# A change to a kernel

A Trainium2 kernel in raw Bass. Each change is traced through the code before it is run; then its result is given, and at the end why.

## The inputs

From the reference program:

~~~python
D_MODEL = 1024
BATCH = 1
SEQ = 512
DEPTH = 1
N_META = 16
ATT_HEADS = 4
ATT_HEAD_DIM = 64
ATT_V_DIM = 2 * ATT_HEAD_DIM
REC_HEADS = 4
REC_DK = 128
REC_DV = 128
ATT_WIDTH = ATT_HEADS * ATT_V_DIM
REC_WIDTH = REC_HEADS * REC_DV
MIX_WIDTH = ATT_WIDTH + REC_WIDTH
COL_SIZES = (
    ATT_HEADS * 2 * ATT_HEAD_DIM,
    ATT_HEADS * 2 * ATT_HEAD_DIM,
    ATT_WIDTH,
    REC_HEADS * REC_DK,
    REC_HEADS * REC_DK,
    REC_WIDTH,
    REC_WIDTH,
)
IN_COLS = sum(COL_SIZES)
SPLIT_POINTS = tuple(int(v) for v in np.cumsum(COL_SIZES)[:-1])
Q_BLOCK = 128
REC_CHUNK = 64
ROPE_THETA = 10000.0
PEER_HEADS = 8
PEER_QUERY_DIM = 256
N_KEYS = 128
N_EXPERTS = N_KEYS * N_KEYS
PEER_TOPK = 16
PEER_BLOCK = 128
EPS = 1e-6
DEPTH_2 = 4
N_MIXERS = 3
EXPAND = 2
D_INNER = EXPAND * D_MODEL
POOL_WINDOWS = (2, 4, 8, 16)
N_POOL_GROUPS = len(POOL_WINDOWS)
POOL_GROUP = D_INNER // N_POOL_GROUPS
CONV_WIDTH = 3
N_HEADS = 16
QK_NOPE_DIM = 128
QK_ROPE_DIM = 64
Q_LORA_RANK = 384
def setup_inputs(seed=0):
    out = dict(first_inputs(seed))
    for name, value in second_inputs(seed + 1).items():
        if name != "x":
            out[name + "_2"] = value
    return out
def setup_inputs(seed=0):
    import zlib
    import numpy as np
    out = dict(_drawn_inputs(seed))
    spreads = {}
    factors = {'diff_lambda_k2': 4.173,
     'pool_norm_2': 2.777,
     'pool_scale_2': 3.941,
     'conv_norm_2': 2.79,
     'mla_norm_2': 8.0,
     'mla_q_norm_2': 8.0,
     'mla_kv_norm_2': 8.0,
     'final_norm_2': 2.795}
    for name, (base, spread) in spreads.items():
        noise = np.random.default_rng([zlib.crc32(name.encode()), seed]).standard_normal(out[name].shape)
        drawn = base * np.exp(spread * noise) if base else spread * noise
        out[name] = __import__('jax').numpy.asarray(drawn.astype(out[name].dtype))
    for name, factor in factors.items():
        out[name] = (out[name] * factor).astype(out[name].dtype)
    return out
~~~

## The kernel

This version passes the check below. Parts that the changes do not touch are left out, as marked.

~~~python
import math
from contextlib import ExitStack
import numpy as np
import concourse.bass as bass
from concourse import mybir
F32 = mybir.dt.float32
F32R = mybir.dt.float32r
BF16 = mybir.dt.bfloat16
PARTS = 3
BATCH = 8
I32 = mybir.dt.int32
U32 = mybir.dt.uint32
# ... lines 13 to 15 left out
P = 128
D = 1024
KD = D // P
T = 512
TT = T // P
M = 16
TM = T + M
# ... lines 23 to 25 left out
HEADS = 4
# ... lines 27 to 36 left out
QL, KL = 3, 2
# ... lines 38 to 44 left out
RING = 4
# ... lines 46 to 77 left out
TILE_AT, N_TILES = _starts(
    (("ak", 4), ("aq", 4), ("rf", 4), ("av", 5), ("rq", 4), ("ri", 5), ("rg", 4), ("wo", 8), ("wq", 16), ("sk", 16),
     ("hid", KEYS), ("pin0", 32), ("pgrp0", 16), ("pout0", 8), ("cin", 64), ("cout", 8),
     ("mlat", 6), ("mz", 16), ("mqr", 8), ("mhead", 48), ("mout", 8),
     ("pin1", 32), ("pgrp1", 16), ("pout1", 8)), 0)
# ... lines 83 to 99 left out
def _weight_places(tile):
# ... lines 101 to 103 left out
    first = (QL + KL) * i + (QL if x == "k" else 0)
# ... lines 105 to 116 left out
    out, step = {}, 0
    for x in range(RING, len(HEAD_SLABS) + RING):
        step = max(step + 1 if x > RING else 0, step_of.get(HEAD_SLAB_LAST[x - RING], -1) + 1)
# ... lines 120 to 127 left out
    for step, products in at_step.items():
# ... lines 129 to 137 left out
        s0, t0 = SLAB_AT[name], TILE_AT[name]
# ... lines 139 to 167 left out
NORMS = (("mix", 8), ("ffn", 8), ("fin1", 0), ("pool0", 8), ("conv", 8), ("mla", 8), ("qlat", 3), ("kvlat", 2), ("pool1", 8), ("fin2", 8))
NORM_I = {name: i for i, (name, _) in enumerate(NORMS)}
NORM_K = dict(NORMS)
NORM_AT, _ = _starts(NORMS, 0)
STREAMED = ("ffn", "pool0", "conv", "mla", "pool1", "fin2")
AHEAD_OF_NORM = ("mix", "ffn", "pool0", "conv", "mla", "pool1")
RAW_AT, _ = _starts([(name, KD) for name in AHEAD_OF_NORM], 0)
RAW_TILES = dict(mix=4, ffn=6, pool0=4, conv=4, mla=6, pool1=4)
SCALED_AT, _ = _starts([(name, RAW_TILES[name]) for name in AHEAD_OF_NORM], 0)
FIRST_OF = dict(mix="ak", ffn="wq", pool0="pin0", conv="cin", mla="mlat", pool1="pin1")
SPLIT_AT, _ = _starts([(name, n) for name, n in NORMS if name in ("mix", "ffn", "pool0", "conv", "mla", "qlat", "kvlat", "pool1")], 0)
# ... lines 179 to 182 left out
CONST_AT, N_CONST = _starts(
# ... lines 184 to 192 left out
        self.eng, self.sem, self.n, self.i, self.per = eng, sem, 0, None, 0
# ... lines 194 to 197 left out
    def wait(self, n=None):
        self.eng.wait_ge(self.sem, at(self.n if n is None else n, self.i, self.per))
# ... lines 200 to 205 left out
def build(nc, a):
    with ExitStack() as ctx:
        psA = ctx.enter_context(nc.psum_tensor("ring_banks", [P, 4, 512], F32))
        psB = ctx.enter_context(nc.psum_tensor("work_banks", [P, 4, 512], F32))
        psBf = psB[:, :, :].rearrange("p b n -> p (b n)")
        top = [0]
        base = (nc.sbuf_base + 255) // 256 * 256
        place = {}
        def region(name, *shape, dtype=F32):
            size = int(np.prod(shape))
            if size >= T and size % 64 == 0:
                top[0] = (top[0] + 63) // 64 * 64
            place[name] = top[0]
            top[0] += (size + 7) // 8 * 8
            assert top[0] <= COLUMNS, (name, top[0])
            return nc.alloc_sbuf_tensor_at(name, [P, *shape], dtype, offset=base + 4 * place[name])[:]
        def halved(name, over, *shape, at=0):
            return nc.alloc_sbuf_tensor_at(name, [P, *shape], BF16, offset=base + 4 * place[over] + 2 * at)[:]
        def rounded(name, over, *shape):
            return nc.alloc_sbuf_tensor_at(name, [P, *shape], F32R, offset=base + 4 * place[over])[:]
        def sem(name):
            return ctx.enter_context(nc.semaphore(name))
# ... lines 228 to 249 left out
        rot = const[:, CONST_AT["rot"]:CONST_AT["rot"] + P]
# ... lines 251 to 256 left out
        stay = top[0]
        def over(name, column, *shape):
            return nc.alloc_sbuf_tensor_at(name, [P, *shape], F32, offset=base + 4 * column)[:]
# ... lines 260 to 268 left out
        raw = region("raw", HEADS * (TM + T))
        kraw = raw[:, 0:HEADS * TM].rearrange("p (h t) -> p h t", h=HEADS)
        qraw = raw[:, HEADS * TM:].rearrange("p (h t) -> p h t", h=HEADS)
        mixed = raw[:, 0:KD * T].rearrange("p (k t) -> p k t", k=KD)
        mixed_lo = rounded("mixed_lo", "raw", KD, T)
        pairT = mixed[:, HEADS:2 * HEADS, :]
        reset = over("reset", place["ms"], HEADS * TM)
        lev = [region("lev0", HEADS, T), over("lev1", place["ms"], HEADS, T)]
        qd, kd = lev[0], over("kd", place["ms"], HEADS, TM)
# ... lines 278 to 281 left out
        shared = top[0]
        kT = region("kT", HEADS, TM)
        qT = region("qT", HEADS, T)
        ropt = region("ropt", TM)
        cosA = region("cosA", TM)
        sinA = region("sinA", TM)
        av = region("av", TT + 1, T)
        probs = region("probs", 2, TM)
        lgm = over("levels", place["ropt"], GLA_LEVELS + 1, P)
# ... lines 291 to 294 left out
        top[0] = shared
# ... lines 296 to 299 left out
        assert top[0] <= place["av"]
        head_sq = [sq[:, 0, 0:T], sq[:, 1, 0:T], late_sq[:, 0, :], late_sq[:, 1, :]]
        top[0] = stay
        early = [region(f"early{b}", T) for b in range(4)]
        expert = top[0]
        it_, jt_, gt_ = region("slot_row", T), region("slot_column", T), region("slot_gate", T)
        peer = top[0]
        stage = [region(f"stage{b}", KEYS // 4, 4, STAGE) for b in range(2)]
        ones_at = top[0]
# ... lines 309 to 319 left out
        top[0] = ones_at
        vhi = [region("vhi0", 4, D, dtype=F32R)]
        top[0] = peer
# ... lines 323 to 338 left out
        top[0] = expert
# ... lines 340 to 346 left out
        assert top[0] <= ones_at
        top[0] = stay
# ... lines 349 to 354 left out
        rcnt = region("rcnt", 4, M)
        pfew = region("pfew", M)
        ptmp = region("ptmp", T)
        top[0] = stay
# ... lines 359 to 363 left out
        top[0] = stay
        mz = region("mz", KI, T)
        mz_lo = rounded("mz_lo", "mz", KI, T)
        latn = region("latn", QL + KL, T)
        lat_lo = rounded("lat_lo", "latn", QL + KL, T)
        lat = region("lat", QL + KL + 1, T)
        lat_hi = rounded("lat_hi", "lat", QL + KL, T)
        cos2 = region("cos2", T)
        sin2 = region("sin2", T)
        rn = region("rn", T)
        ropek = region("ropek", T)
        qrope = region("qrope", 8, T)
        qh = region("qh", 4, T)
        kh = over("kh", (place["ms"] + 63) // 64 * 64, 4, T)
        vh = [region("vh0", TT, 4, P), over("vh1", place["lat"] + (QL + KL) * T, TT, 4, P)]
        mp = [region("mp0", 2, T), over("mp1", place["sq"], 2, T)]
        posi, ang = sin2, mp[0][:, 1, :]
        mpT = region("mpT", 2, TT, P)
        mmax = region("mmax", 2, 2)
# ... lines 383 to 388 stand in the diff
            def raw(k):
                out = []
                for half in range(2):
                    x, n = half * KD + k, 0
# ... lines 393 to 397 left out
            return raw
        mix_raw = (place["kT"] + 63) // 64 * 64
        raw_mix = nc.alloc_sbuf_tensor_at("raw_mix", [P, 2, KD, TM], F32R, offset=base + 4 * mix_raw)[:]
        raw_x = dict(
            mix=lambda k: [raw_mix[:, half, k, 0:T] for half in range(2)],
            ffn=raw_parts("ffn", (place["lev0"], 2 * KD)),
            pool0=raw_parts("pool0", (place["vhi0"], KD), (place["gbuf"], 4), (place["ge"], 4)),
            conv=raw_parts("conv", (place["y_lo"], KD), (place["y_hi"], KD)),
            mla=raw_parts("mla", (place["cbuf"], 2 * KD)),
            pool1=raw_parts("pool1", (place["pooled_hi"] + 2 * T, KD), (place["zb"] + 2 * T, KD)))
        raw_m = raw_mix[:, :, :, T:TM]
        late = nc.alloc_sbuf_tensor_at("late_tokens", [P, 2, KD, TH + M], F32R, offset=base + 4 * ((place["q_rec"] + 63) // 64 * 64))[:]
# ... lines 410 to 418 left out
        s_tab = sem("tables_loaded")
# ... lines 420 to 438 left out
        out_ = sem("tile_taken")
# ... lines 440 to 445 left out
        roots_in = sem("root_table_in")
        rtr = sem("root_ready")
        xnr = sem("normed_ready")
# ... lines 449 to 458 stand in the diff
        a_s = sem("att_scores")
        a_m = sem("att_max")
        a_p = sem("att_probs")
# ... lines 462 to 543 left out
        def _(sp):
            def load_slab(src, s, j, i=None):
                if s >= RING:
                    step = 0 if i is None else FREED[s] - FREED[s - RING]
# ... lines 548 to 561 stand in the diff
                        if k == 15:
                            sp.wait_ge(done, TILE_AT["mout"] + last + 1)
                        else:
                            sp.wait_ge(m_q, sum(OUT_ORDER[8 * y + 7][1] < 15 for y in range(x - RING + 1)))
                        sp.dma_start(slot[(s0 + x) % RING], src[s0 + x - base].rearrange("p (k m) -> p k m", k=8)).then_inc(loaded[(s0 + x) % RING], 16)
                    return
                s = s0 + RING
                if turns > 1:
                    with sp.Fori(0, turns) as i:
                        for r in range(RING):
                            load_slab(src, s + r, s + r - base, i)
# ... lines 573 to 578 stand in the diff
                sp.dma_start(hT[:, k, :], a["xT"][:, k, :]).then_inc(s_x[k], 16)
                if k == 3:
                    load_slab(a["w1"], 1, 1)
            sp.dma_start(hM, a["metaT"]).then_inc(s_meta, 16)
            for s in (2, 3):
                load_slab(a["w1"], s, s)
            sp.dma_start(const, a["const"]).then_inc(s_in, 16)
            for name, n in _FIRST[1:]:
                layer(name, n)
                if name == "aq":
# ... lines 589 to 595 stand in the diff
                    sp.wait_ge(s_rope, 2 * HEADS)
                    sp.dma_start(lgm, a["levels"]).then_inc(s_tab3, 16)
            for s in range(U_AT, U_AT + RING):
                load_slab(a["u"], s, s - U_AT)
            def next_u(u, i=None):
# ... lines 601 to 606 left out
                dst = a["early"][u] if i is None else a["early"][bass.ds(i * 4 + u, 1)].rearrange("o p t -> (o p) t")
                sp.dma_start(dst, early[u % 4]).then_inc(p_hw[u % 4], 16)
# ... lines 609 to 654 left out
            for s in range(SLAB_AT["pin0"], SLAB_AT["pin0"] + RING):
                load_slab(a["w2"], s, s - N_FIRST - KEYS)
            sp.wait_ge(p_yd, 1)
            sp.dma_start(rcnt, a["counts"]).then_inc(s_tab2, 16)
            for name, n in _SECOND:
                layer(name, n, first=name != "pin0")
                if name == "mlat":
                    sp.wait_ge(done, TILE_AT["cout"] + 8)
                    sp.dma_start(posi.bitcast(I32), a["positions"]).then_inc(s_tab2, 16)
            for k in range(KD):
                sp.wait_ge(xnr, NORM_AT["fin2"] + k + 1)
# ... lines 666 to 668 left out
        def _(pool):
# ... lines 670 to 687 left out
            pool.wait_ge(s_rope, 2 * HEADS)
# ... lines 689 to 702 left out
            split_slabs(SLAB_AT["mlat"], SLAB_AT["pin1"] - SLAB_AT["mlat"])
# ... lines 704 to 706 left out
        def _(pe):
            def norm(name, meta=False):
                n, k0, kn = NORM_I[name], NORM_AT[name], NORM_K[name]
# ... lines 710 to 723 left out
            def spread_tokens(name):
                pe.wait_ge(n_f, STREAMED.index(name) + 1)
                for x in range(2 if name == "pool0" else 1):
                    for c in range(TT):
                        factor = token_rstd[:, x, c:c + 1].to_broadcast([P, P])
                        mm = pe.matmul(psB[:, 2 - x, c * P:(c + 1) * P], factor, ident, start=True, stop=True)
                mm.then_inc(n_sp, 1)
            def sum_heads(first, bank):
                for h in range(HEADS):
                    pe.wait_ge(h_sq, first + h + 1)
# ... lines 734 to 737 left out
            def spread_factor(h, bank):
                for c in range(TT):
                    factor = head_factor[:, h, c:c + 1].to_broadcast([P, P])
# ... lines 741 to 746 left out
            def both_sums(k):
                x = NORM_AT["pool0"] + k
# ... lines 749 to 777 left out
            def in_halves(bank, r, w, first, second, size, k):
                for part, x in ((1, 0), (0, 1), (0, 0)):
                    start, stop = k == 0 and part == 1, k == 7 and part + x == 0
                    pe.matmul(psA[:, bank, 0:TH], w[part], first[x], start=start, stop=stop)
# ... lines 782 to 809 left out
            def project8(name, n, x=(xh, xlo), between=None, fresh=None, done_tiles=0):
                s0, t0 = SLAB_AT[name], TILE_AT[name]
                def tiles(r0, count, i, first=0):
                    for r in range(r0, r0 + count):
                        slab_in(pe, s0 + first + r, i)
                        free_bank(t0 + first + r, i, 4)
# ... lines 816 to 836 left out
                first = 4 if fresh or between else 0
                if n - first >= 4 and (fresh or n > 4):
                    with pe.Fori(0, (n - first) // 4) as i:
                        for r in range(4):
                            tiles(r, 1, i, first)
# ... lines 842 to 852 left out
            def project16(name, x, ready, base=0):
                s0, t0 = SLAB_AT[name], TILE_AT[name]
                with pe.Fori(0, 2) as i:
                    for r in range(4):
                        bank = free_bank(t0 + r, i, 4)
                        for half in range(2):
                            if r == 0:
                                pe.wait_ge(ready, base + 8 * half + 8)
# ... lines 861 to 865 left out
            def tokens_first(name, meta_bank, between):
                s0, t0 = SLAB_AT[name], TILE_AT[name]
                for r in range(4):
                    between(r)
                    slab_in(pe, s0 + r)
                    for t in range(TT + 1):
                        if r == 0 and t < TT:
                            free_bank(t0 + t)
                        bank = psA[:, (t0 + t) % RING, :] if t < TT else psB[0:M, meta_bank, :]
                        for k in (2 * r, 2 * r + 1):
                            w = tuple(v.rearrange("p k m -> p (k m)")[:, k % 2 * 512:k % 2 * 512 + 512] for v in slab(s0 + r))
                            x = pick((xh, xlo), k, slice(t * P, t * P + P)) if t < TT else pick((xmh, xmlo), k)
                            mm = product(pe, bank, x, w, k == 0, k == 7)
                    mm.then_inc(done, 1 if r < 3 else 2)
            pe.wait_ge(s_ones, 1)
            first_tiles_of_all()
# ... lines 882 to 904 stand in the diff
                s0, t = SLAB_AT[name], TILE_AT[name] + r
                if k0 == 0:
                    pe.wait_ge(out_, t)
                bank = psA[:, 0, :]
# ... lines 909 to 923 left out
            def scores(n):
# ... lines 925 to 931 left out
                for k0, k1 in zip(cuts, cuts[1:]):
                    for p in range(2):
                        q = qT[64 * p:64 * p + 64, h, i * P:(i + 1) * P]
                        pe.matmul(psBf[:, 2 * T * p + k0:2 * T * p + k1], q, kT[64 * p:64 * p + 64, h, k0:k1],
# ... lines 936 to 950 left out
            def weigh(n):
# ... lines 952 to 956 left out
                for kb in range(i + 1):
                    pe.matmul(o, av[:, kb, h * P:(h + 1) * P], wT[:, kb, :], start=(kb == 0), stop=False)
                pe.matmul(o, av[0:M, TT, h * P:(h + 1) * P], wT[0:M, TT, :], start=False, stop=True).then_inc(a_o, 1)
# ... lines 960 to 1069 left out
            project8("wq", 16, fresh=(xnr, NORM_AT["ffn"]), done_tiles=6)
# ... lines 1071 to 1124 left out
            def spread(g, gi, first=False):
                b = g % 2
                for r in range(4):
                    pe.wait_ge(p_w, at(4 * g + r + 1, gi, 8))
                    pe.wait_ge(p_vs, at(4 * g + r + 1, gi, 8))
                    for d in range(KD):
                        mm = product(pe, out_bank(d), pick((vhi[b], vlo[b]), r, slice(d * P, (d + 1) * P)),
                                     (ghi[:, b, :, r, :], glo[:, b, r, :]), first and r == 0, False)
# ... lines 1133 to 1145 left out
            spread(0, None, first=True)
# ... lines 1147 to 1152 left out
            def pool_layer(j):
                first_tiles(f"pool{j}")
                project8(f"pin{j}", 32, fresh=(xnr, NORM_AT[f"pool{j}"]), done_tiles=4)
# ... lines 1156 to 1172 left out
            project8("cin", 64, fresh=(xnr, NORM_AT["conv"]), done_tiles=4)
            project16("cout", (yh, yb), c_y)
            first_tiles("mla")
            def norm_keys(r):
# ... lines 1177 to 1190 stand in the diff
                    w = 3 * t + k
                    if w % 8 == 0:
# ... lines 1193 to 1200 stand in the diff
                pe.wait_ge(out_, TILE_AT["mhead"] + max(j - 1, 0))
                parts = _weight_places((x, i))
                for k, (kind, slab_i, column) in enumerate(parts):
                    s = SLAB_AT["mhead"] + HEAD_SLABS.index((kind, slab_i))
                    slab_in(pe, s)
                    if x == "v":
                        w = tuple(v.rearrange("p k m -> p (k m)")[:, k * T:(k + 1) * T] for v in slab(s))
                        mm = product(pe, bank, pick(ln, QL + k, slice(i % TT * P, (i % TT + 1) * P)), w, k == 0, k == KL - 1)
                    else:
                        mm = product(pe, bank, pick(slab(s), column), pick(ln, k + (QL if x == "k" else 0)),
                                     k == 0, k == len(parts) - 1)
                mm.then_inc(done, 1)
            def mla_scores(s):
                p, n = divmod(s, TT)
                keys, here = (n + 1) * P, slice(n * P, (n + 1) * P)
                if n == 0:
                    pe.wait_ge(out_, TILE_AT["mhead"] + HEAD_TILE_N["k", 2 * p + 1] + 1)
                    pe.wait_ge(s_rope, 2 * HEADS + 2 + p)
# ... lines 1219 to 1222 left out
                for e in range(2):
                    rows = slice(64 * e, 64 * e + 64)
                    pe.matmul(psB[:, e, 0:keys], qrope[rows, p, here], ropek[rows, 0:keys], start=False, stop=False)
# ... lines 1226 to 1228 left out
            def mla_turn(s):
# ... lines 1230 to 1233 left out
                else:
                    pe.wait_ge(s_rope, 2 * HEADS + 9)
# ... lines 1236 to 1239 left out
            def mla_weigh(s):
# ... lines 1241 to 1243 left out
                if n == 0 and p % 2 == 0:
                    pe.wait_ge(out_, TILE_AT["mhead"] + HEAD_TILE_N["v", 2 * p + TT - 1] + 1)
# ... lines 1246 to 1252 left out
            def out_product(x):
# ... lines 1254 to 1256 left out
                if k == 0:
                    if r < 2:
                        pe.wait_ge(out_, TILE_AT["mhead"] + len(HEAD_TILES))
# ... lines 1260 to 1265 left out
                mm = product(pe, psA[:, (tout + r) % RING, :], pick(slab(mout + x // 8), x % 8), pick((xx, mz_lo), k, slice(0, T)),
                             k == 0, k == 15)
                if k == 15:
                    mm.then_inc(done, 1)
# ... lines 1270 to 1276 stand in the diff
            for j in range(4, 8):
                head_tile(j)
            for s in range(STEPS):
                p, n = divmod(s, TT)
# ... lines 1281 to 1297 left out
        def _(act):
# ... lines 1299 to 1301 left out
            def lat_squares(name, first):
                act.wait_ge(out_, TILE_AT["mlat"] + first + NORM_K[name])
                for k in range(NORM_K[name]):
                    x = NORM_AT[name] + k
                    act.wait_ge(squ, x - 1)
                    act.activation(sq[:, x % 2, 0:T], lat[:, first + k, :], ACT.Square).then_inc(sqr, 1)
# ... lines 1308 to 1319 left out
            def norm(name, ready=None, during=(), behind=(), takes=None, ahead=()):
                k0, kn = NORM_AT[name], NORM_K[name]
# ... lines 1322 to 1373 left out
            def take_scaled(name, dst, r, func=ACT.Copy):
                act.wait_ge(scl, SCALED_AT[name] + r + 1)
                act.activation(dst, psA[:, (TILE_AT[FIRST_OF[name]] + r) % RING, :], func).then_inc(out_, 1)
            def take(dst, t, i=None, per=0, func=ACT.Copy, rows=P, bank=None):
                act.wait_ge(done, at(t + 1, i, per))
                act.activation(dst, psA[0:rows, t % RING if bank is None else bank, :], func).then_inc(out_, 1)
            def take_key(r):
                act.wait_ge(scl, SCALED_AT["mix"] + r + 1)
                act.activation(kraw[:, r, 0:M], psB[:, r, TH:TH + M], ACT.Copy)
                act.activation(kraw[:, r, M:M + TH], psA[:, r, 0:TH], ACT.Copy)
                act.activation(kraw[:, r, M + TH:TM], psB[:, r, 0:TH], ACT.Copy).then_inc(out_, 1)
# ... lines 1385 to 1391 left out
            for r in range(4):
                take(qraw[:, r, :], TILE_AT["aq"] + r)
                slab_high(SLAB_AT["rf"] + r)
# ... lines 1395 to 1398 left out
            for r in range(4):
                act.wait_ge(done, TILE_AT["rf"] + r + 1)
                act.activation(kk[:, r, 0:TH], psA[:, (TILE_AT["rf"] + r) % RING, 0:TH], ACT.Sigmoid)
                act.activation(kk[:, r, TH:TM], psB[:, r, 0:TH + M], ACT.Sigmoid).then_inc(out_, 1)
                slab_high(SLAB_AT["av"] + r)
# ... lines 1404 to 1407 left out
            act.wait_ge(done, TILE_AT["av"] + TT + 1)
            for t in range(TT):
                act.activation(av[:, t, :], psA[:, (TILE_AT["av"] + t) % RING, :], ACT.Copy).then_inc(out_, 1)
            act.activation(av[0:M, TT, :], psB[0:M, 3, :], ACT.Copy).then_inc(out_, 1)
# ... lines 1412 to 1587 left out
            def pool_layer(j):
                s0 = SLAB_AT[f"pin{j}"]
                t0 = TILE_AT[f"pin{j}"]
                def first(r):
# ... lines 1592 to 1631 left out
            def lat_highs(name, first):
                for k in range(NORM_K[name]):
                    act.wait_ge(xsc, SPLIT_AT[name] + k + 1)
                    act.activation(lat_hi[:, first + k, :], latn[:, first + k, :], ACT.Copy).then_inc(xhi, 1)
# ... lines 1636 to 1649 left out
            act.activation(sin2, sin2, ACT.Sin).then_inc(m_tab, 1)
# ... lines 1651 to 1660 left out
            def take_head(j):
                x, i = HEAD_TILES[j]
                if x == "v" and i >= TT:
                    act.wait_ge(s_rope, 2 * HEADS + 9)
                    act.wait_ge(m_v, max(8 * (i // TT - 1), 1))
                dst = (qh[:, i % 4, :] if x == "q" else kh[:, i % 4, :] if x == "k" else
# ... lines 1667 to 1707 left out
        def _(dve):
# ... lines 1709 to 1721 left out
            def token_newton(name):
# ... lines 1723 to 1729 left out
                return dve.scalar_tensor_tensor(factor, factor, 1.5, root, ALU.add, ALU.mult)
            def token_factors(name):
                first = int(name == "pool0")
                if first:
                    dve.wait_ge(squ, NORM_AT["pool0"] + KD)
                    sums_at = psB[:, 0, 0:2 * TT].rearrange("p (c x) -> p x c", x=2)
                else:
                    dve.wait_ge(tot, STREAMED.index(name) + (name == "ffn"))
                    sums_at = psB[:, 3, 0:TT].unsqueeze(1)
                dve.tensor_scalar(token_ms[:, first, :], sums_at[:, 0, :], 1.0 / D, EPS, ALU.mult, ALU.add).then_inc(msr, 1)
                if name == "pool0":
# ... lines 1741 to 1747 left out
                    dve.tensor_scalar(mean, mean, EPS, None, ALU.add).then_inc(msr, 1)
# ... lines 1749 to 1755 left out
                if name in FIRST_OF:
                    step(dve.tensor_copy(rstd[:, 0:T], psB[:, 2, :]))
                    if first:
# ... lines 1759 to 1768 left out
            def norm(name, src, dst, g, meta=False, width=D):
                k0, kn = NORM_AT[name], NORM_K[name]
# ... lines 1771 to 1773 left out
                else:
                    dve.wait_ge(squ, k0 + kn)
                    w = T
                    if meta:
                        w = TM
                        dve.tensor_scalar(ms[:, T:TM], psB[:, 2, 0:M], 1.0 / width, EPS, ALU.mult, ALU.add)
                    dve.tensor_scalar(ms[:, 0:T], psB[:, 3, :], 1.0 / width, EPS, ALU.mult, ALU.add).then_inc(msr, 1)
                    newton(name, rstd[:, 0:w], w)
                    factor = rstd[:, 0:T]
                if NORM_I[name]:
                    dve.wait_ge(xnr, k0)
                wide = name in SPLIT_AT
                def lo(k):
                    dve.wait_ge(xhi, SPLIT_AT[name] + k + 1)
                    if name.endswith("lat"):
                        x = k + QL * (name == "kvlat")
# ... lines 1790 to 1792 left out
                    dve.tensor_tensor(low, full, high.bitcast(F32), ALU.subtract).then_inc(xnr, 1)
                for k in range(kn):
# ... lines 1795 to 1798 left out
                    if name in STREAMED and wide and k >= banks:
                        dve.wait_ge(xnr, k0 + k - banks + 1)
                    dve.scalar_tensor_tensor(dst(k), src(k), g(k), factor, ALU.mult, ALU.mult).then_inc(xsc if wide else xnr, 1)
# ... lines 1802 to 1814 left out
            def factor_of_heads(n, bank):
                dve.wait_ge(h_su, n)
                sums_of = psB[:, bank, 0:HEADS * TT].rearrange("p (h c) -> p h c", c=TT)
                dve.tensor_scalar(head_ms, sums_of, 1.0 / P, EPS, ALU.mult, ALU.add).then_inc(h_ms, 1)
# ... lines 1819 to 1823 left out
                dve.scalar_tensor_tensor(head_factor, head_factor, 1.5, head_root, ALU.add, ALU.mult).then_inc(h_f, 1)
# ... lines 1825 to 1833 left out
            def add_square(name, k):
                x = NORM_AT[name] + k
# ... lines 1836 to 1838 left out
                ins = dve.tensor_tensor(total, total, square, ALU.add) if k else dve.tensor_copy(total, square)
                ins.then_inc(squ, 1)
            def add_tiles(name, then, upto=0):
                s0, t0 = SLAB_AT[name], TILE_AT[name]
                for k in range(KD):
                    dve.wait_ge(done, t0 + k + 1)
                    dve.tensor_tensor(hT[:, k, :], hT[:, k, :], psA[:, (t0 + k) % RING, :], ALU.add).then_inc(out_, 1)
# ... lines 1846 to 1877 left out
            dve.tensor_reduce(lamc[:, 0:2], lamp, AX_X, ALU.add).then_inc(s_lam, 1)
# ... lines 1879 to 1881 left out
            step(dve.reciprocal(lamc[:, 6:8], lamc[:, 6:8]))
            step.wait()
            step(dve.tensor_tensor(lamc[:, 2:4], lamc[:, 2:4], lamc[:, 6:8], ALU.mult))
            step.wait()
# ... lines 1886 to 1914 stand in the diff
                pair = psBf.rearrange("p (a n) -> p a n", a=2)[:, :, 0:keys]
                dve.wait_ge(a_s, n + 1)
                if n and i == 0:
                    dve.wait_ge(a_c, n)
# ... lines 1919 to 1936 left out
            def sums():
# ... lines 1938 to 1940 left out
                dve.tensor_tensor_scan(cflat, reset, cflat, 0.0, ALU.mult, ALU.add).then_inc(g_cs, 1)
            def key_difference():
                creal = cum[:, :, 0:T].rearrange("p h (c t) -> p h c t", t=P)
                last = creal[:, :, :, P - 1:P].to_broadcast([P, HEADS, TT, P])
                step(dve.tensor_tensor(kd[:, :, 0:T].rearrange("p h (c t) -> p h c t", t=P), last, creal, ALU.subtract))
                dve.tensor_tensor(kd[:, :, T:TM], cum[:, :, TM - 1:TM].to_broadcast([P, HEADS, M]), cum[:, :, T:TM],
# ... lines 1947 to 1950 left out
            def difference(lv):
                half = P >> (lv + 1)
                lo, hi = halves(cum[:, :, 0:T], half)
                mid = lo[:, :, :, half - 1:half].to_broadcast([P, HEADS, T // (2 * half), half])
# ... lines 1955 to 1963 left out
            def pairs_of(lv):
                half = P >> (lv + 1)
                late = lgm[:, lv, :].bitcast(U32).rearrange("p (b t) -> p b t", t=2 * half)[:, :, half:2 * half]
                for pair in range(2):
# ... lines 1968 to 1970 left out
                    dst = pairT[:, 2 * pair:2 * pair + 2, :].rearrange("p h (c b t) -> p (h c) b t", c=TT, t=2 * half)
                    dve.copy_predicated(dst[:, :, :, half:2 * half],
                                        late.unsqueeze(1).to_broadcast([P, 2 * TT, P // (2 * half), half]),
                                        psA[:, 1 + pair, :].rearrange("p (x b t) -> p x b t", x=2 * TT, t=half)).then_inc(g_c, 1)
            def diagonal(heads):
                mask = lgm[:, GLA_LEVELS, :].bitcast(U32).unsqueeze(1).to_broadcast([P, TT, P])
# ... lines 1977 to 2012 left out
            for n in range(1, TT):
                dve.wait_ge(g_u, n + 1)
                dve.wait_ge(g_s, n)
                for h in range(HEADS):
                    ins = dve.scalar_tensor_tensor(state[:, n, h, :], state[:, n - 1, h, :], el[:, h, n - 1:n],
                                                   psB[:, n, h * P:(h + 1) * P], ALU.mult, ALU.add)
# ... lines 2019 to 2050 left out
            def best16(rows):
                first, cut, second = [], [], []
                for row, rest, best, where in rows:
                    first.append(step(dve.max(best[:, 0:8], row)))
                for x, (row, rest, best, where) in enumerate(rows):
                    step.wait(first[x])
                    cut.append(step(dve.match_replace(rest, best[:, 0:8], row, -3e38)))
                for row, rest, best, where in rows:
                    step(dve.max_index(where[:, 0:8], best[:, 0:8], row))
                for x, (row, rest, best, where) in enumerate(rows):
                    step.wait(cut[x])
                    second.append(step(dve.max(best[:, 8:16], rest)))
                for x, (row, rest, best, where) in enumerate(rows):
# ... lines 2064 to 2124 left out
            def onehots(t0, i):
                every = iota16.unsqueeze(1).to_broadcast([P, BATCH, P])
                low = 0
                for x in range(2 * STAGE // BATCH):
                    token, b = t0 + BATCH * x, BATCH * (x % 2)
                    c = slice(token, token + BATCH) if i is None else bass.ds(i * 2 * STAGE + token, BATCH)
                    def row(v):
# ... lines 2132 to 2173 left out
            for d in range(KD):
                dve.wait_ge(p_yd, d + 1)
                bank = psA[:, d, :] if d < 4 else psB[:, d - 4, :]
                dve.tensor_tensor(hT[:, d, :], hT[:, d, :], bank, ALU.add).then_inc(p_ya, 1)
                dve.wait_ge(p_ya, d + 1)
                raw_split("pool0", d)
            def pool_layer(j):
# ... lines 2181 to 2187 left out
                def pool_tile(g, m, i):
# ... lines 2189 to 2191 left out
                    u = src = upad[:, m % 2, :]
                    for x in range(g + 1):
                        dst = win[x % 2]
                        step(dve.tensor_tensor(dst[:, M:TM], src[:, M:TM], src[:, M - (1 << x):TM - (1 << x)], ALU.add))
                        step.wait()
                        src = dst
                    low, high = ((v[:, m, :] if i is None else v[:, bass.ds(i * 2 + m, 1), :].rearrange("p o n -> p (o n)"))
                                 for v in (pooled, pooledh))
                    step(dve.scalar_tensor_tensor(ptmp, src[:, M:TM], 1.0 / WINDOWS[g], u[:, M:TM], ALU.mult, ALU.subtract))
                    step(dve.tensor_tensor(pfew, src[:, M:2 * M], rcnt[:, g, :], ALU.mult))
                    step.wait()
                    dve.tensor_tensor(ptmp[:, 0:M], pfew, u[:, M:2 * M], ALU.subtract).then_inc(u_f, 1)
# ... lines 2204 to 2253 left out
            def conv_tile(m, i):
# ... lines 2255 to 2263 left out
                step(dve.scalar_tensor_tensor(cacc[:, 1, :], chpad[:, 1:T + 1], conv_w(1, m, i), cacc[:, 0, :], ALU.mult, ALU.add))
                step.wait()
                step(dve.scalar_tensor_tensor(cacc[:, 0, :], chpad[:, 2:T + 2], conv_w(2, m, i), cacc[:, 1, :], ALU.mult, ALU.add))
# ... lines 2267 to 2289 left out
            add_tiles("cout", "mla", SLAB_AT["mlat"])
            dve.wait_ge(out_, TILE_AT["cout"] + 8)
            norm_stream("mla")
            norm("qlat", lambda k: lat[:, k, :], lambda k: latn[:, k, :], lambda k: pcol("qlat", k), width=QL * P)
            norm("kvlat", lambda k: lat[:, QL + k, :], lambda k: latn[:, QL + k, :], lambda k: pcol("kvlat", k), width=KL * P)
# ... lines 2295 to 2305 left out
            for dst, quarter in ((sin2, 0.0), (cos2, 0.25)):
                step(dve.tensor_scalar(rn, ang, 1.0 / turn, quarter, ALU.mult, ALU.add))
                step.wait()
                step(dve.tensor_scalar(rn, rn, magic, None, ALU.add))
                step.wait()
                step(dve.tensor_scalar(rn, rn, magic, None, ALU.subtract))
                step.wait()
                src = ang
                for c in (c1, c2, c3):
                    step(dve.scalar_tensor_tensor(dst, rn, -c, src, ALU.mult, ALU.add))
                    step.wait()
                    src = dst
                step(dve.tensor_scalar(dst, dst, quarter * turn, None, ALU.add))
                step.wait()
                dve.tensor_scalar(dst, dst, 3.1415925, -3.1415925, ALU.min, ALU.max).then_inc(m_ang, 1)
            dve.wait_ge(m_tab, 2)
            sign = const[:, CONST_AT["sign"]:CONST_AT["sign"] + 1]
# ... lines 2323 to 2333 stand in the diff
            def mla_max(s):
                keys, x = (s % TT + 1) * P, s % 2
                dve.wait_ge(m_s, s + 1)
                step(dve.tensor_reduce(mmax[:, x, :], psB[:, 0:2, 0:keys], AX_X, ALU.max))
# ... lines 2338 to 2382 left out
def _constants():
    p = np.arange(P)
    rot = np.zeros((P, P), np.float32)
    rot[p // 64 * 64 + (p % 64 + 32) % 64, p] = 1.0
# ... lines 2387 to 2390 left out
    const = np.concatenate([np.eye(P, dtype=np.float32), rot, causal, iota, freq[p % 32][:, None], sign[:, None]], axis=1)
# ... lines 2392 to 2405 left out
    return dict(const=f(const), cosA=f(cos, dtype=np.float32), sinA=f(sin, dtype=np.float32), levels=f(levels),
                reset=f(reset), counts=f(counts))
def _layout(x):
# ... lines 2409 to 2411 left out
    for name, c in zip(("aq", "ak", "av", "rq", "rf", "ri", "rg"), range(0, 7 * 512, 512)):
        part[name] = w_in[:, c:c + 512]
    rows = {n: part[n].reshape(4, 2, P, 512).transpose(0, 2, 1, 3).reshape(4, P, SLAB) for n in ("av", "ri")}
    sub = x["peer_subkeys"][0].reshape(2, 8, KEYS, P).transpose(0, 3, 1, 2).reshape(2, P, SLAB)
    w1 = np.concatenate([rows[n] if n in rows else _slabs(_tiles(part[n])) for n in ("ak", "aq", "rf", "av", "rq", "ri", "rg")] +
# ... lines 2417 to 2429 left out
    qup = x["mla_w_q_up_2"][0].reshape(QL * P, MLA_HEADS, 192)
    kvup = x["mla_w_kv_up_2"][0].reshape(KL * P, MLA_HEADS, 256)
    tiles = np.concatenate([v[:, h, 0:P].reshape(-1, P, P) for h in range(MLA_HEADS) for v in (qup, kvup)])
    parts = {("w", i): tiles[8 * i:8 * i + 8].transpose(1, 0, 2).reshape(P, SLAB) for i in range(MLA_HEADS * (QL + KL) // 8)}
    for i in range(MLA_HEADS // 4):
        parts["v", i] = kvup[:, 4 * i:4 * i + 4, P:].reshape(KL, P, T).transpose(1, 0, 2).reshape(P, SLAB)
    heads = [parts[x] for x in HEAD_SLABS]
    wo = _tiles(x["mla_w_out_2"][0])
    mla = [_slabs(_tiles(np.concatenate([w[:, 0:640], kr, kr], axis=1))), _slabs(_tiles(w[:, 704:])),
           _slabs(_tiles(qup[:, :, P:].reshape(QL * P, MLA_HEADS * 64))), np.stack(heads),
# ... lines 2440 to 2453 left out
def kernel(**inputs):
# ... lines 2455 to 2460 left out
    a["early"] = nc.dram_tensor("early", (KEYS, P, T), F32, kind="Internal").ap()
# ... lines 2462 to 2465 left out
~~~

## The check

Each version is built for the chip and then run in the instruction-level simulator with its race detector on. The run must end, and the outputs must be finite and agree with the reference within bounds. A version can fail by a data race, a semaphore race, a deadlock, NaN or inf, wrong values, a read of memory that it has not written, or a refusal by the build. The simulator fills memory that was never written with NaN and refuses most reads of bytes that still belong to an earlier tile. The race detector takes semaphore waits and drains, with what follows from them, as order. Queue order serves between TensorE's matmuls and transposes, except in the row-tile case below; on another engine it does not order a compute instruction's write after an earlier compute instruction's read, whatever the distance. It also counts as data races, when nothing orders them, two engines on one PSUM bank and 32-partition quadrant, reads included; two matmuls from different row tiles of one tiling mode into one bank and quadrant; and two Pool instructions in which different Q7 cores both read or both write the same 16 partitions, the cores being counted from each operand's start partition. A wait on an engine's compute instruction covers its earlier compute instructions. Most reads of SBUF or PSUM bytes last written under another tensor's name are refused, padding included.

## Change 1, to the kernel above

~~~diff
--- before.py
+++ after.py
@@ -383,6 +383,10 @@
         mneg = region("mneg", 2, 2)
         msum = region("msum", 2, 2)
         mrec = region("mrec", 2, 2)
+        swapped = [region("swapped0", T)]
+        assert top[0] <= place["rcnt"]
+        top[0] = place["pfew"]
+        swapped += [region(f"swapped{x}", T) for x in range(1, 3)]
         def raw_parts(name, *columns):
             parts = [nc.alloc_sbuf_tensor_at(f"raw_{name}{i}", [P, n, T], F32R, offset=base + 4 * column)[:]
                      for i, (column, n) in enumerate(columns)]
@@ -449,10 +453,9 @@
         own = sem("vector_steps")
         s_lam = sem("lambda_sums")
         s_lame = sem("lambda_exps")
-        s_perm = sem("rotated")
+        s_swapped = [sem(f"swapped{x}_landed") for x in range(3)]
         s_rope = sem("roped")
-        s_mrot = sem("meta_rotated")
-        s_mrope = sem("meta_roped")
+        s_turned = [sem(f"turned{j}_landed") for j in range(2 * HEADS)]
         s_cst = sem("first_rope_ready")
         s_f = sem("f_ready")
         s_g = sem("log_f_ready")
@@ -548,14 +551,28 @@
                     sp.wait_ge(done, at(FREED[s - RING], i, step))
                 piece = src[j] if i is None else src[bass.ds(i * RING + j, 1)].rearrange("o p n -> p (o n)")
                 sp.dma_start(slot[s % RING], piece.rearrange("p (k m) -> p k m", k=8)).then_inc(loaded[s % RING], 16)
+            def swap_halves(t):
+                x = lat[:, QL + KL, :] if t < 0 else qrope[:, t, :]
+                dst = swapped[(t + 1) % 3]
+                sp.wait_ge(out_, TILE_AT["mlat"] + 6 if t < 0 else TILE_AT["mqr"] + t + 1)
+                if t >= 2:
+                    sp.wait_ge(s_rope, 2 * HEADS + t - 1)
+                for row in range(0, P, 32):
+                    sp.dma_start(dst[row:row + 32], x[row ^ 32:(row ^ 32) + 32]).then_inc(s_swapped[(t + 1) % 3], 16)
             def layer(name, n, first=True):
                 s0 = SLAB_AT[name]
                 src, base = (a["w1"], 0) if s0 < N_FIRST else (a["w2"], N_FIRST + KEYS)
                 turns = (n - RING) // RING if name != "mhead" else 0
-                for s in range(s0, s0 + min(n, RING) if first else s0):
+                for s in range(s0, s0 + (1 if name == "mhead" else min(n, RING)) if first else s0):
                     load_slab(src, s, s - base)
                 if n <= RING:
                     return
+                if name == "mhead":
+                    for x in range(RING):
+                        for t in ((-1, 0, 1), (2, 3, 4), (5, 6), (7,))[x]:
+                            swap_halves(t)
+                        if x + 1 < RING:
+                            load_slab(src, s0 + x + 1, s0 + x + 1 - base)
                 if name == "mout":
                     for x in range(RING, n):
                         last, k = OUT_ORDER[8 * (x - RING) + 7]
@@ -573,6 +590,11 @@
                     s += turns * RING
                 for s in range(s, s0 + n):
                     load_slab(src, s, s - base)
+            def turn_halves(j):
+                x, dst = (kraw[:, j, :], kT[:, j, :]) if j < HEADS else (qraw[:, j - HEADS, :], qT[:, j - HEADS, :])
+                sp.wait_ge(out_, j + 1)
+                for row in range(0, P, 32):
+                    sp.dma_start(dst[row:row + 32], x[row ^ 32:(row ^ 32) + 32]).then_inc(s_turned[j], 16)
             load_slab(a["w1"], 0, 0)
             sp.dma_start(par, a["par"]).then_inc(s_par, 16)
             for k in range(KD):
@@ -589,7 +611,11 @@
                     sp.wait_ge(done, TILE_AT["ak"] + 4)
                     sp.dma_start(cosA, a["cosA"]).then_inc(s_tab, 16)
                     sp.dma_start(sinA, a["sinA"]).then_inc(s_tab, 16)
+                    for j in range(HEADS):
+                        turn_halves(j)
                 if name == "rf":
+                    for j in range(HEADS, 2 * HEADS):
+                        turn_halves(j)
                     sp.wait_ge(xm_l, 1)
                     sp.dma_start(reset, a["reset"]).then_inc(s_tab3, 16)
                 if name == "rq":
@@ -882,23 +908,7 @@
             project8("aq", 4, fresh=(xnr, 0))
             pe.wait_ge(s_in, 16)
             project_with_meta("rf")
-            def rotate(j):
-                pe.wait_ge(out_, j + 1)
-                if j >= 2:
-                    pe.wait_ge(s_rope, j - 1)
-                src = kraw[:, j, M:TM] if j < HEADS else qraw[:, j - HEADS, :]
-                pe.matmul(psB[:, j % 2, :], rot, src, start=True, stop=True).then_inc(s_perm, 1)
-            def rotate_some(r):
-                if r == 1:
-                    pe.wait_ge(out_, TILE_AT["rf"] + 4)
-                    for h in range(HEADS):
-                        mm = pe.matmul(psB[:, 2, h * M:(h + 1) * M], rot, kraw[:, h, 0:M], start=True, stop=True)
-                    mm.then_inc(s_mrot, 1)
-                for j in ((), (0, 1), (2, 3, 4), (5, 6))[r]:
-                    rotate(j)
-            tokens_first("av", 3, rotate_some)
-            rotate(7)
-            pe.wait_ge(s_mrope, 1)
+            tokens_first("av", 3, lambda r: None)
             pe.wait_ge(s_rope, 2 * HEADS)
             pe.wait_ge(out_, TILE_AT["av"] + TT + 1)
             def filler(name, r, k0, k1):
@@ -1177,14 +1187,7 @@
                 if r == 0:
                     norm("kvlat")
             project8("mz", 16, between=norm_keys, fresh=(xnr, NORM_AT["mla"]))
-            pe.wait_ge(out_, TILE_AT["mlat"] + 6)
-            pe.wait_ge(xnr, NORM_AT["kvlat"] + KL)
-            pe.matmul(psB[:, 2, :], rot, lat[:, QL + KL, :], start=True, stop=True).then_inc(s_perm, 1)
             s0, t0 = SLAB_AT["mqr"], TILE_AT["mqr"]
-            def rotate_queries(t):
-                pe.wait_ge(out_, t0 + t + 1)
-                pe.wait_ge(s_rope, 2 * HEADS + max(t, 1))
-                pe.matmul(psB[:, 2 + (t + 1) % 2, :], rot, qrope[:, t, :], start=True, stop=True).then_inc(s_perm, 1)
             for t in range(8):
                 bank = free_bank(t0 + t)
                 for k in range(QL):
@@ -1193,8 +1196,6 @@
                         slab_in(pe, s0 + w // 8)
                     mm = product(pe, bank, pick(slab(s0 + w // 8), w % 8), pick((lat_hi, lat_lo), k), k == 0, k == QL - 1)
                 mm.then_inc(done, 1)
-                if t:
-                    rotate_queries(t - 1)
             def head_tile(j):
                 ln, (x, i) = (lat_hi, lat_lo), HEAD_TILES[j]
                 bank = psA[:, j % 2, :]
@@ -1270,7 +1271,6 @@
                 elif x % 8 == 7:
                     mm.then_inc(m_q, 1)
             head_tile(0)
-            rotate_queries(7)
             for j in range(1, 4):
                 head_tile(j)
             mla_scores(0)
@@ -1886,29 +1886,21 @@
             step(dve.scalar_tensor_tensor(lamc[:, 4:5], lamc[:, 2:3], LAM_INIT, lamc[:, 3:4], ALU.add, ALU.subtract))
             step(dve.tensor_scalar(lamc[:, 5:6], pcol("att"), 1.0 - LAM_INIT, None, ALU.mult))
             dve.wait_ge(s_lame, 2)
+            dve.wait_ge(s_tab, 32)
+            for j in range(2 * HEADS):
+                dve.wait_ge(s_turned[j], 64)
+                if j:
+                    dve.wait_ge(s_rope, j)
+                x, dst, w = (kraw[:, j, :], kT[:, j, :], TM) if j < HEADS else (qraw[:, j - HEADS, :], qT[:, j - HEADS, :], T)
+                step(dve.tensor_tensor(dst, dst, sinA[:, TM - w:TM], ALU.mult))
+                step(dve.tensor_tensor(ropt[:, 0:w], x, cosA[:, TM - w:TM], ALU.mult))
+                step.wait()
+                dve.tensor_tensor(dst, dst, ropt[:, 0:w], ALU.add).then_inc(s_rope, 1)
             dve.wait_ge(out_, TILE_AT["rf"] + 4)
             for h in range(HEADS):
                 step(dve.tensor_scalar(cum[:, h, :], kk[:, h, :], lb[:, 1, h:h + 1], lb[:, 0, h:h + 1], ALU.mult, ALU.add))
             step.wait()
             dve.tensor_scalar(kk, cum, -1.0, 1.0, ALU.mult, ALU.add).then_inc(s_f, 1)
-            dve.wait_ge(s_tab, 32)
-            dve.wait_ge(s_mrot, 1)
-            kmeta, rmeta = kraw[:, :, 0:M], ropt[:, 0:HEADS * M].rearrange("p (h m) -> p h m", h=HEADS)
-            cmeta, smeta = (v[:, 0:M].unsqueeze(1).to_broadcast([P, HEADS, M]) for v in (cosA, sinA))
-            step(dve.tensor_tensor(rmeta, psB[:, 2, 0:HEADS * M].rearrange("p (h m) -> p h m", h=HEADS), smeta, ALU.mult))
-            step(dve.tensor_tensor(kT[:, :, 0:M], kmeta, cmeta, ALU.mult))
-            step.wait()
-            dve.tensor_tensor(kT[:, :, 0:M], kT[:, :, 0:M], rmeta, ALU.add).then_inc(s_mrope, 1)
-            dve.wait_ge(s_mrope, 1)
-            for j in range(2 * HEADS):
-                dve.wait_ge(s_perm, j + 1)
-                if j:
-                    dve.wait_ge(s_rope, j)
-                raw, dst = (kraw[:, j, M:TM], kT[:, j, M:TM]) if j < HEADS else (qraw[:, j - HEADS, :], qT[:, j - HEADS, :])
-                step(dve.tensor_tensor(ropt[:, 0:T], psB[:, j % 2, :], sinA[:, M:TM], ALU.mult))
-                step(dve.tensor_tensor(dst, raw, cosA[:, M:TM], ALU.mult))
-                step.wait()
-                dve.tensor_tensor(dst, dst, ropt[:, 0:T], ALU.add).then_inc(s_rope, 1)
             def maxima(n):
                 i = n % TT
                 keys = M + (i + 1) * P
@@ -2323,11 +2315,11 @@
             step(dve.tensor_scalar(sin2, sin2, sign, None, ALU.mult))
             step.wait()
             for t in range(-1, 8):
-                dve.wait_ge(s_perm, 2 * HEADS + t + 2)
+                dve.wait_ge(s_swapped[(t + 1) % 3], 64 * ((t + 1) // 3 + 1))
                 dve.wait_ge(s_rope, 2 * HEADS + t + 1)
                 raw = lat[:, QL + KL, :] if t < 0 else qrope[:, t, :]
                 dst = ropek if t < 0 else raw
-                step(dve.tensor_tensor(rn, psB[:, 2 + (t + 1) % 2, :], sin2, ALU.mult))
+                step(dve.tensor_tensor(rn, swapped[(t + 1) % 3], sin2, ALU.mult))
                 step(dve.tensor_tensor(dst, raw, cos2, ALU.mult))
                 step.wait()
                 dve.tensor_tensor(dst, dst, rn, ALU.add).then_inc(s_rope, 1)
~~~

### Trace

1. Hunks in order.
 - Regions: `swapped0` follows `mrec`, with an assert against `place["rcnt"]`; `swapped1` and `swapped2` start from `pfew`.
 - Semaphores: `s_perm`, `s_mrot` and `s_mrope` go; three `s_swapped` and eight `s_turned` come.
 - SP: `swap_halves(t)`; mhead slabs are loaded one at a time between swaps.
 - SP: `turn_halves(j)`, DMAs from `kraw`/`qraw` into `kT`/`qT`, called at the "aq" and "rf" hooks.
 - PE: the first rotations go; `tokens_first` gets an empty `between`.
 - PE: the rope-key rotation and `rotate_queries` go, with waits on `out_` and `xnr`.
 - DVE: first rope moves ahead of the wait for rf and works on `kT`/`qT` in place.
 - DVE: the second rope reads `swapped` instead of psB banks 2 and 3.

2. Permutation. `rot[p // 64 * 64 + (p % 64 + 32) % 64, p] = 1.0` gives output p the input p XOR 32. The DMA pairs rows 0 with 32, 32 with 0, 64 with 96 and 96 with 64. This is the same map. Each DMA keeps its partitions in dim 0 and copies F32 to F32, which is legal on the SP queue.

3. First group, j=0. SP waits `out_ >= 1`, which `take_key(0)` gives after its third copy, so all 528 columns of `kraw[:,0,:]` exist. Four DMAs add 64 to `s_turned[0]`. DVE waits 64, the full total, which the Trainium skill's DMA page requires before data counts as landed. j=3 waits 4; j=4 waits 5 and reads `qraw[:,0,:]`; j=7 waits 8. Each j has its own semaphore, so no other transfer fills a count.

4. Does the early write to `kT` meet `raw_mix`? That tensor starts at `kT` rounded up and has 2*8*528 = 8448 columns, over `kT`, `qT`, `ropt` and the tables. SP has already passed `sp.wait_ge(done, TILE_AT["ak"] + 4)`, and `RAW_TILES` gives mix four tiles, all of ak. PE is finished with it by then. `cosA` and `sinA` already relied on that wait.

5. `late_tokens` sits at `q_rec`, with 16*272 = 4352 columns. Previously `kT` was written only after rf had been taken; now it is written before. If `q_rec` lay over `kT`, this would be a race. Its region line is left out. What is printed is that `raw_mix` holds `kT` while ak runs, and that `filler` multiplies later tiles amid attention, when `kT` and `qT` are live; a `q_rec` over them would not suit that. This makes overlap unlikely but does not exclude it.

6. DVE rope, j=0: w=528; `dst*sinA` and `x*cosA` into `ropt`, then `step.wait()`, then the add and `s_rope` 1. j=1 waits `s_rope >= 1` before rewriting `ropt`. j=4: w=512, so the table slice is 16:528, the old `M:TM`. j=7 ends at 8. Metadata columns 0:16 are now in the full k pass, so `s_mrope` is subsumed by `pe.wait_ge(s_rope, 2 * HEADS)`.

7. Circular waits at the start? SP has loaded the aq slabs before waiting `out_` 1 to 4, and the rf slabs before waiting 5 to 8. ACT's `take(qraw...)` alternates with `slab_high(SLAB_AT["rf"] + r)`, whose slabs are already requested. SP goes on to av. DVE's rope needs only the tables and the turns. No cycle appears.

8. psB after the removal. rf is read by ACT from psB banks 0 to 3. The av meta product enters psB bank 3 at r=0, t=TT. The old rf wait came at r=1, so it did not guard this. At r=0, t=3, `free_bank(15)` waits for tile 11 to be taken, that is `out_` 12 = rf+4. Scores then wait for `out_` av+5. The banks are ordered.

9. Second group, slots. t=-1,2,5 use slot 0; 0,3,6 slot 1; 1,4,7 slot 2. DVE waits 64, 128, 192 on each. Reuse at t=2 waits `s_rope >= 9`, which follows the t=-1 rope; t=3 waits 10; t=7 waits 14, the rope of t=4. Each earlier wait has passed before the next increments start, so there is neither a data race nor a semaphore race. DVE overwrites `qrope[:,t,:]` only after the swap's 64.

10. SP order against PE. mhead slab 0 follows mz. Slab 1 needs mqr slab 0 freed: w=0..7, so tile 2 done; before it come swaps -1,0,1 (`out_` mqr+2). Slab 2 needs tile 5 (w=15); before it swap 4 needs `out_` mqr+5 and `s_rope` 11. Slab 3 needs tile 7; before it swap 6 needs mqr+7. For its bank, PE tile 5 needs only tile 1 taken. A hang would need ACT to wait for slab 2 before taking tile 4, or the like; ACT's lines there are left out. After `swap_halves(7)`, loading resumes at `s0 + RING`. No slab is skipped.

11. Bytes of the swap buffers. The assert keeps `swapped0` below `rcnt`, whose counts are still needed by pool1, and the other two start past it. mlat's raw operands in `cbuf` are finished at `out_` mlat+6. Each buffer is written on 128 partitions by 512 columns under its own name before DVE reads it. `COLUMNS` and the total cannot be formed.

12. Removed waits at mqr. `pe.wait_ge(xnr, NORM_AT["kvlat"] + KL)` stood before products that read `lat_hi` and `lat_lo`. The mqr loop now has only `free_bank` and `slab_in`. For t=0, `free_bank` needs mz tile 12 taken by ACT. mqr reads only the QL part. DVE runs all of norm qlat, lows included, before norm kvlat. If ACT's kvlat root or `lat_highs("kvlat", ...)` precedes its take of mz tile 12, then DVE's qlat lows reach PE through `out_`. PE itself makes the kvlat sums at mz r=0, so ACT's kvlat squares come no later than its first mz takes, and the root naturally follows. That ACT text is left out, so the order is probable, not shown.

13. Head tiles read kvlat halves. `head_tile(0)` waits `out_` >= mhead start, which includes every mqr take. In the old code `rotate_queries(0)` held up tile 2 until the t=-1 rope was done, which needed `m_tab` 2, so ACT's sines precede its take of tile 2. They follow DVE's `m_ang`, issued after all kvlat lows. That closes the head tiles without the deleted wait.

14. Other users. `mla_scores(0)` waits `s_rope` 10, covering `ropek` and query 0. `vh1` lies over `lat` slot 5 and `cos2`; ACT waits `s_rope` 17 there, and DVE by then has waited for every swap. `mla_turn` keeps its wait on 17.

15. Weighing. The riskiest access is PE's read of `lat_lo` at mqr tile 0 without the `xnr` wait; the closing line would be `free_bank` through ACT's kvlat work. Next come the placement of `late_tokens` and ACT's slab order near mqr. None is shown to fail, and the printed counts all agree. The forecast is a pass, with a data race at mqr as the main alternative.

Verdict before the run: it passes the check (chance of passing: 66 in 100).

### Result

The version passed the check.

## Why change 1 passed

A near version read memory that it had not written, or went out of bounds:

~~~text
RuntimeError: Attempt to read data for sbuf tensor rcnt_169 (id: 126) accessed memory that's potentially conflicting with
  - swapped_199 (line 221, 
~~~

From that version to this one:

~~~diff
--- before.py
+++ after.py
@@ -384,5 +384,8 @@
         msum = region("msum", 2, 2)
         mrec = region("mrec", 2, 2)
-        swapped = region("swapped", 4, T)
+        swapped = [region("swapped0", T)]
+        assert top[0] <= place["rcnt"]
+        top[0] = place["pfew"]
+        swapped += [region(f"swapped{x}", T) for x in range(1, 3)]
         def raw_parts(name, *columns):
             parts = [nc.alloc_sbuf_tensor_at(f"raw_{name}{i}", [P, n, T], F32R, offset=base + 4 * column)[:]
@@ -451,5 +454,5 @@
         s_lam = sem("lambda_sums")
         s_lame = sem("lambda_exps")
-        s_swapped = [sem(f"swapped{x}_landed") for x in range(4)]
+        s_swapped = [sem(f"swapped{x}_landed") for x in range(3)]
         s_rope = sem("roped")
         s_turned = [sem(f"turned{j}_landed") for j in range(2 * HEADS)]
@@ -551,10 +554,10 @@
             def swap_halves(t):
                 x = lat[:, QL + KL, :] if t < 0 else qrope[:, t, :]
-                dst = swapped[:, (t + 1) % 4, :]
+                dst = swapped[(t + 1) % 3]
                 sp.wait_ge(out_, TILE_AT["mlat"] + 6 if t < 0 else TILE_AT["mqr"] + t + 1)
-                if t >= 3:
-                    sp.wait_ge(s_rope, 2 * HEADS + t - 2)
+                if t >= 2:
+                    sp.wait_ge(s_rope, 2 * HEADS + t - 1)
                 for row in range(0, P, 32):
-                    sp.dma_start(dst[row:row + 32], x[row ^ 32:(row ^ 32) + 32]).then_inc(s_swapped[(t + 1) % 4], 16)
+                    sp.dma_start(dst[row:row + 32], x[row ^ 32:(row ^ 32) + 32]).then_inc(s_swapped[(t + 1) % 3], 16)
             def layer(name, n, first=True):
                 s0 = SLAB_AT[name]
@@ -2313,9 +2316,9 @@
             step.wait()
             for t in range(-1, 8):
-                dve.wait_ge(s_swapped[(t + 1) % 4], 64 * ((t + 1) // 4 + 1))
+                dve.wait_ge(s_swapped[(t + 1) % 3], 64 * ((t + 1) // 3 + 1))
                 dve.wait_ge(s_rope, 2 * HEADS + t + 1)
                 raw = lat[:, QL + KL, :] if t < 0 else qrope[:, t, :]
                 dst = ropek if t < 0 else raw
-                step(dve.tensor_tensor(rn, swapped[:, (t + 1) % 4, :], sin2, ALU.mult))
+                step(dve.tensor_tensor(rn, swapped[(t + 1) % 3], sin2, ALU.mult))
                 step(dve.tensor_tensor(dst, raw, cos2, ALU.mult))
                 step.wait()
~~~

The easiest place to break was the placement of the swap buffers. `rcnt` is loaded once, by `sp.dma_start(rcnt, a["counts"])`, before the layers of `_SECOND`. It is still read by `dve.tensor_tensor(pfew, src[:, M:2 * M], rcnt[:, g, :], ALU.mult)`, and `pool1` comes after the MLA layer.

The near version placed one region of 4 * 512 = 2048 columns straight after `mrec`. Its message reports a read of `rcnt_169` in memory that conflicts with `swapped_199`. The message does not say which read; likely it is the one in `pool1`.

Here `swapped0` alone lies below, held by `assert top[0] <= place["rcnt"]`. The other two start at `place["pfew"]`, past the 64 columns of `rcnt`. The bytes of `pfew` and `ptmp` are safe to take: `pool_tile` writes both before reading them.

With three buffers, reuse is ordered by `if t >= 2` and `sp.wait_ge(s_rope, 2 * HEADS + t - 1)`. Swap 2 waits for 9, which the t=-1 rope gives; swap 7 waits for 14, from the rope of t=4. DVE waits for 64, 128 and 192 per buffer, full totals of four DMAs at 16 each.

The deciding rule comes from the check and the message: the simulator refuses most reads of bytes last written under another tensor's name, this read of `rcnt` included.

On a chip. No chip run of this version is shown, and a pass in the simulator leaves that open.

The trace in hindsight. The forecast was right. Step 11 meets the near version's fault with the assert, and step 9 closes the reuse. Step 11 also says that `pool1` still needs the counts in `rcnt`, but it does not say that `pfew` and `ptmp`, which the other two buffers overlay, are rewritten before use. Step 14 names only part of what `vh1` covers: its 4 * 4 * 128 = 2048 columns also take in `sin2` and `rn`.

Step 5 guessed where `q_rec` lies; step 10 left ACT's slab order open; step 11 could not form `COLUMNS`; step 12 rested on ACT lines left out. The pass settles these for the simulator: no overlap fault, hang, refusal or race at mqr was reported. Step 12's race, named as the main alternative, is not in the passing version as far as the detector sees. Step 13 closes the head tiles, given that ACT waits for `m_ang` before its sines; that wait is in lines left out.

To carry over. When new buffers are laid over a region shared by several layers, check for each tensor beneath whether a later layer reads it without rewriting it. When the number of buffers changes, recount the reuse wait and the per-buffer totals together.
